# A change to a kernel

A Trainium2 kernel in Tile. Each change is traced through the code before it is run; then its result is given, and at the end why.

## The inputs

From the reference program:

~~~python
D_MODEL = 1024
BATCH = 1
SEQ = 2048
DEPTH = 1
HEAD_DIM = 64
FOX_HEADS = 8
SB_HEADS = 4
POOL_GROUPS = 4
POOL_WINDOWS = (2, 4, 8, 16)
POOL_GROUP_DIM = 64
FOX_W = FOX_HEADS * HEAD_DIM
SB_W = SB_HEADS * HEAD_DIM
POOL_W = POOL_GROUPS * POOL_GROUP_DIM
D_MIX = FOX_W + POOL_W + SB_W
Q_BLOCK = 128
EPS = 1e-6
NEG = -1e30
IN_SPLITS = (
    FOX_W, FOX_W, FOX_W, FOX_W,
    FOX_HEADS,
    POOL_W, POOL_W,
    SB_W, SB_W, SB_W, SB_W,
)
D_IN = sum(IN_SPLITS)
kernel_name = "hybrid_fox_pool_stickbreak_parallel_heads"
_drawn_inputs = setup_inputs
def setup_inputs(seed: int = 0) -> dict:
    key = jax.random.key(seed)
    ks = jax.random.split(key, 10)
    x = jax.random.normal(ks[0], (BATCH, SEQ, D_MODEL), jnp.float32)
    norm_g = 1.0 + 0.02 * jax.random.normal(ks[1], (DEPTH, D_MODEL), jnp.float32)
    w_in = jax.random.normal(ks[2], (DEPTH, D_MODEL, D_IN), jnp.float32) * D_MODEL ** -0.5
    b_f = jax.random.uniform(ks[3], (DEPTH, FOX_HEADS), jnp.float32, 1.0, 4.0)
    q_norm_g = 1.0 + 0.02 * jax.random.normal(ks[4], (DEPTH, HEAD_DIM), jnp.float32)
    k_norm_g = 1.0 + 0.02 * jax.random.normal(ks[5], (DEPTH, HEAD_DIM), jnp.float32)
    w_pool = jax.random.normal(ks[6], (DEPTH, POOL_GROUPS, POOL_GROUP_DIM, POOL_GROUP_DIM), jnp.float32) * POOL_GROUP_DIM ** -0.5
    pool_scale = 1.0 + 0.02 * jax.random.normal(ks[7], (DEPTH, POOL_W), jnp.float32)
    w_out = jax.random.normal(ks[8], (DEPTH, D_MIX, D_MODEL), jnp.float32) * D_MIX ** -0.5
    return {"x": x, "norm_g": norm_g, "w_in": w_in, "b_f": b_f, "q_norm_g": q_norm_g,
            "k_norm_g": k_norm_g, "w_pool": w_pool, "pool_scale": pool_scale, "w_out": w_out}
def setup_inputs(seed=0):
    import zlib
    import numpy as np
    out = dict(_drawn_inputs(seed))
    spreads = {}
    factors = {'norm_g': 5.034, 'q_norm_g': 8.0, 'k_norm_g': 8.0, 'pool_scale': 8.0}
    for name, (base, spread) in spreads.items():
        noise = np.random.default_rng([zlib.crc32(name.encode()), seed]).standard_normal(out[name].shape)
        drawn = base * np.exp(spread * noise) if base else spread * noise
        out[name] = __import__('jax').numpy.asarray(drawn.astype(out[name].dtype))
    for name, factor in factors.items():
        out[name] = (out[name] * factor).astype(out[name].dtype)
    return out
~~~

## The kernel

This version passes the check below.

~~~python
import math
from contextlib import ExitStack
import concourse.bass as bass
import concourse.tile as tile
from concourse import mybir
from concourse._compat import with_exitstack
from concourse.masks import make_identity
F32 = mybir.dt.float32
F16 = mybir.dt.float16
BF16 = mybir.dt.bfloat16
AF = mybir.ActivationFunctionType
ALU = mybir.AluOpType
AX = mybir.AxisListType
PSUM = bass.MemoryType.PSUM
DRAM = bass.MemoryType.DRAM
P = 128
KT = 8
D = 1024
HD = 64
NH = 4
EPS = 1e-6
HS = 1024.0
WS = 32768.0
QS = 4096.0
PS = 16384.0
BS = 1024.0
NEG = -2.0 ** 120
LB = 5
LEAD = 10
DEPTH = 3
TB = 5
PB = 5
FHIA = "sv"
FHIB = "v"
FLO = "gg"
SHI = "sv"
SLO = "gg"
SA = "v"
LX = 3
PAT = [9, 9, 10, 10, 11, 11, 12, 12, 13, 13, 14, 14, 15, 15, 15, 15]
XTRA = 32
LEAD0 = 8
LEADS = {}
VB = 5
GB = 1
XD = 8
HQ = "yyyyyyyy"
HF = 3
LAH = (1, 1, 1, 1, 1)
XB = 2
HPX = (0, 0, 0, 0, 0)
QB4 = "y"
QW = "y"
QPARK = "s"
QLX = "s"
QGAT = "s"
QCD = "g"
QSPR = "s"
QMIX = "y"
QOL = "s"
QOR = "s"
QOUT = "y"
PN = 4
MN = 2
ML = 1
OA = 1
IA = (1,)
IB = (0, 15)
IS = (0, 15)
IO = (0,)
M1 = 2
M2 = 1
M3 = 3
M4 = 1
HOOK = 3
X1 = 1
X0 = 2
PBK = 5
CU0 = 3
RO0 = 6
LTA = (16, 16, 20)
LTB = (16, 16, 20)
LTS = (10, 10, 10)
KB = 5
QB = 1
QNB = 1
QTB = 3
WINDOWS = (2, 4, 8, 16)
@with_exitstack
def hybrid(ctx: ExitStack, tc, xN, w_in, w_out, ng, b_f, qg, kg, w_pool, p_scale, bands, out):
    nc = tc.nc
    v, s, g, t, sy = nc.vector, nc.scalar, nc.gpsimd, nc.tensor, nc.sync
    S = xN.shape[0]
    NT = S // P
    CH = min(1024, S)
    const = ctx.enter_context(tc.tile_pool(name="const", bufs=1))
    wpl = ctx.enter_context(tc.tile_pool(name="wpl", bufs=KT))
    big = ctx.enter_context(tc.tile_pool(name="big", bufs=1))
    xp = ctx.enter_context(tc.tile_pool(name="xp", bufs=2))
    at = ctx.enter_context(tc.tile_pool(name="at", bufs=2))
    sm = ctx.enter_context(tc.tile_pool(name="sm", bufs=3))
    pj = ctx.enter_context(tc.tile_pool(name="pj", bufs=3, space=PSUM))
    ps = ctx.enter_context(tc.tile_pool(name="ps", bufs=2, space=PSUM))
    po = ctx.enter_context(tc.tile_pool(name="po", bufs=1, space=PSUM))
    def pick(pattern, k):
        return {"v": v, "g": g, "s": s}[pattern[k % len(pattern)]]
    def dq(k):
        return {"y": sy, "s": s, "g": g}[k]
    dr = ctx.enter_context(tc.tile_pool(name="dr", bufs=1, space=DRAM))
    mix = [dr.tile([P, D], F32, name=f"mix{j}", tag=f"mix{j}") for j in range(NT)]
    gat = [dr.tile([P, D], F32, name=f"gat{j}", tag=f"gat{j}") for j in range(NT)]
    xTd = [dr.tile([P, 2, KT, P], F16, name=f"xTd{j}", tag=f"xTd{j}") for j in range(NT)]
    cd = [dr.tile([8, P], F32, name=f"cd{j}", tag=f"cd{j}") for j in range(NT)]
    s.preload_act_table_set("natural_log_exp_and_others")
    ident = const.tile([P, P], F32, name="ident")
    make_identity(nc, ident)
    ones = const.tile([P, P], F32, name="ones")
    g.memset(ones, 1.0)
    tri = const.tile([P, P], F32, name="tri")
    g.affine_select(tri, ones, [[-1, P]], ALU.is_ge, 0.0, base=0, channel_multiplier=1)
    id16 = const.tile([P, P], BF16, name="id16")
    g.tensor_copy(id16, ident)
    zero = at.tile([P, P], BF16, name="zero", tag="oa")
    g.memset(zero, 0.0)
    cmask = const.tile([P, P], BF16, name="cmask")
    g.affine_select(cmask, zero, [[1, P]], ALU.is_ge, NEG, base=0, channel_multiplier=-1)
    ngt = const.tile([P, KT], F32, name="ngt")
    bft = const.tile([P, 8], F32, name="bft")
    qgt = const.tile([P, HD], F32, name="qgt")
    kgt = const.tile([P, HD], F32, name="kgt")
    gain = const.tile([P, HD], F32, name="gain")
    gmax = const.tile([P, 1], F32, name="gmax")
    ginv = const.tile([P, 1], F32, name="ginv")
    c1 = const.tile([P, 1], F32, name="c1")
    c1i = const.tile([P, 1], F32, name="c1i")
    def gains():
        v.tensor_tensor(gain, qgt, kgt, ALU.mult)
        v.tensor_reduce(gmax, gain, AX.X, ALU.max, apply_absolute_value=True)
        v.tensor_scalar(gmax, gmax, 1e-20, None, ALU.max, ALU.bypass)
        v.reciprocal(ginv, gmax)
        v.tensor_scalar(gain, gain, ginv[:, 0:1], None, ALU.mult, ALU.bypass)
        v.tensor_scalar(c1, gmax, 1.0 / (8.0 * QS * QS), None, ALU.mult, ALU.bypass)
        v.reciprocal(c1i, c1)
    tiny = const.tile([P, 1], F32, name="tiny")
    g.memset(tiny, 1e-30)
    nsum = const.tile([P, 8], F32, name="nsum")
    g.memset(nsum, 0.0)
    def rsqrt(y, a, n, tag):
        l_ = sm.tile([P, n], F32, name=f"l_{tag}", tag=f"rs{n}")
        s.activation(l_, a, AF.Ln)
        s.activation(y, l_, AF.Exp, scale=-0.5)
        q_ = sm.tile([P, n], F32, name=f"q_{tag}", tag=f"rs{n}")
        v.tensor_tensor(q_, y, y, ALU.mult)
        v.tensor_tensor(q_, q_, a, ALU.mult)
        v.tensor_scalar(q_, q_, -0.5, 1.5, ALU.mult, ALU.add)
        v.tensor_tensor(y, y, q_, ALU.mult)
    class Weights:
        def __init__(self, name, src, c0, widths, gains):
            self.name, self.src, self.c0, self.widths, self.gains = name, src, c0, widths, gains
            self.n = sum(widths)
            self.fa = const.tile([P, KT * len(widths)], F32, name=f"fa{name}")
            self.nf = KT * len(widths)
        def raw(self, kt, a, what):
            c = self.c0 + sum(self.widths[:a])
            wr = xp.tile([P, self.widths[a]], F32, name=f"{what}{self.name}_{kt}_{a}", tag="raw", bufs=LX)
            dq(QW).dma_start(wr, self.src[kt * P:(kt + 1) * P, c:c + self.widths[a]])
            return wr
        def measure(self, kt):
            for a, n in enumerate(self.widths):
                wr = self.raw(kt, a, "wm")
                junk = at.tile([P, n], BF16, name=f"jk{self.name}_{kt}_{a}", tag="pp", bufs=PB)
                acc = self.fa[:, a * KT + kt:a * KT + kt + 1]
                s.activation(junk, wr, AF.Square, scale=ngt[:, kt:kt + 1] if self.gains else 1.0, accum_out=acc)
        def scale(self):
            nm = self.name
            fs = sm.tile([P, 2], F32, name=f"fs{nm}", tag="fs", bufs=1)
            g.memset(fs, 0.0)
            v.tensor_reduce(fs[:, 0:1], self.fa[:, 0:self.nf], AX.X, ALU.add)
            pb = ps.tile([P, 1024], F32, name=f"pb{nm}", tag="sp")
            t.matmul(pb[:, 0:2], ones, fs, start=True, stop=True)
            sw = const.tile([P, 1], F32, name=f"sw{nm}")
            s.activation(sw, pb[:, 0:1], AF.Ln, bias=tiny[:, 0:1])
            s.activation(sw, sw, AF.Exp, scale=-0.5)
            v.tensor_scalar(sw, sw, WS, None, ALU.mult, ALU.bypass)
            iw = const.tile([P, 1], F32, name=f"iw{nm}")
            v.reciprocal(iw, sw)
            ks = const.tile([P, KT], F32, name=f"ks{nm}")
            if self.gains:
                v.tensor_scalar(iw, iw, 1.0 / HS, None, ALU.mult, ALU.bypass)
                v.tensor_scalar(ks, ngt, sw[:, 0:1], None, ALU.mult, ALU.bypass)
            else:
                v.tensor_copy(ks, sw.broadcast_to([P, KT]))
            self.ks, self.iw, self.sw = ks, iw, sw
        def load(self, into):
            self.w = []
            for kt in range(KT):
                row = []
                for a, n in enumerate(self.widths):
                    wr = self.raw(kt, a, "wr")
                    wt = into(kt, a)
                    sc = self.ks[:, kt:kt + 1]
                    s.activation(wt[:, 0, :], wr, AF.Copy, scale=sc)
                    v.scalar_tensor_tensor(wt[:, 1, :], wr, sc, wt[:, 0, :], ALU.mult, ALU.subtract)
                    row.append(wt)
                self.w.append(row)
                yield kt
        def slots(self, kt, a):
            if a:
                return const.tile([P, 2, self.widths[a]], F16, name=f"w{self.name}_{kt}_{a}")
            return wpl.tile([P, 2, self.widths[a]], F16, name=f"w{self.name}_{kt}", tag="w")
        def fetch(self, kt):
            n = self.widths[0]
            if kt == 0:
                self.held = big.tile([P, KT, n], F32, name="held", tag="aux")
                self.heldf = at.tile([P, KT, self.widths[1]], F32, name="heldf", tag="qn", bufs=QNB)
                s.dma_start(self.heldf, self.src[:, self.c0 + n:self.c0 + self.n].rearrange("(k p) c -> p k c", p=P))
                self.raw = lambda kt, a, what: self.heldf[:, kt] if a else self.held[:, kt]
            sy.dma_start(self.held[:, kt], self.src[kt * P:(kt + 1) * P, self.c0:self.c0 + n])
        def weigh(self, kt, eng):
            held = self.held[:, kt]
            junk = at.tile([P, self.widths[0]], BF16, name=f"jh_{kt}", tag="pp", bufs=PB)
            acc = self.fa[:, kt:kt + 1]
            if eng is s:
                s.activation(junk, held, AF.Square, scale=ngt[:, kt:kt + 1], accum_out=acc)
            else:
                v.tensor_tensor_reduce(junk, held, held, self.g2[:, kt:kt + 1], 0.0, ALU.mult, ALU.add, acc)
        def weigh_few(self):
            self.g2 = sm.tile([P, KT], F32, name="g2", tag="g2", bufs=1)
            v.tensor_tensor(self.g2, ngt, ngt, ALU.mult)
            jf = sm.tile([P, KT, 8], F32, name="jf", tag="jf", bufs=1)
            v.tensor_tensor(jf, self.heldf, ngt.unsqueeze(2).broadcast_to([P, KT, 8]), ALU.mult)
            v.tensor_tensor(jf, jf, jf, ALU.mult)
            v.tensor_reduce(self.fa[:, KT:KT + 1], jf, AX.XY, ALU.add)
    def project(psum, x, w, a, c0, n):
        for kt in range(KT):
            wt = w.w[kt][a]
            for i, (xa, wa) in enumerate(((0, 0), (0, 1), (1, 0))):
                t.matmul(psum, x[:, xa, kt, :], wt[:, wa, c0:c0 + n], start=(kt == 0 and i == 0), stop=(kt == KT - 1 and i == 2))
            yield
    def together(gens, extra=None):
        for kt in range(KT):
            if extra:
                next(extra)
            for gen in gens:
                next(gen)
                yield
    def pairs16(hi, lo, src, scale):
        s.activation(hi, src, AF.Copy, scale=scale)
        v.scalar_tensor_tensor(lo, src, scale, hi, ALU.mult, ALU.subtract)
    def rows_of(j):
        xn = xp.tile([P, D], F32, name=f"xn{j}", tag="raw", bufs=LX)
        sy.dma_start(xn, xN[j * P:(j + 1) * P, :])
        return xn
    def squares(j, xn):
        junk = at.tile([P, D], BF16, name=f"xj{j}", tag="pp", bufs=PB)
        ssq = sm.tile([P, 1], F32, name=f"ssq{j}", tag="ssq")
        s.activation(junk, xn, AF.Square, accum_out=ssq)
        return ssq
    def unit_of(j, ssq):
        v.tensor_scalar(ssq, ssq, 1.0 / D, EPS, ALU.mult, ALU.add)
        r = sm.tile([P, 1], F32, name=f"r{j}", tag="r")
        rsqrt(r, ssq, 1, f"x{j}")
        v.tensor_scalar(r, r, HS, None, ALU.mult, ALU.bypass)
        return r
    def make_x(j, rows=None):
        if rows is None:
            xn = rows_of(j)
            rows = xn, unit_of(j, squares(j, xn))
        xn, r = rows
        return transpose_rows(xn, r, f"x{j}", j)
    def transpose_rows(src, scale, tag, park=None):
        pp = at.tile([P, 2 * D], F16, name=f"pp{tag}", tag="pp", bufs=PB)
        pairs16(pp[:, 0:D], pp[:, D:2 * D], src, scale[:, 0:1])
        x = xp.tile([P, 2, KT, P], F16, name=f"xT{tag}", tag="xT", bufs=XB)
        sy.dma_start_transpose(x.rearrange("p a k t -> p (a k) t"), pp)
        if park is not None:
            keep_x(park, x)
        return x
    def keep_x(j, x):
        dq(QPARK).dma_start(xTd[j], x)
    def load_x(j, ph):
        x = xp.tile([P, 2, KT, P], F16, name=f"xT{ph}{j}", tag="xT", bufs=XB)
        dq(QLX).dma_start(x, xTd[j])
        return x
    def chunks(base):
        c0 = base
        while c0 < S:
            e = min(S, (c0 // CH + 1) * CH)
            yield c0, e
            c0 = e
    def scores(h, qT, Kc, c0, c1_, tag, mask):
        sp = ps.tile([P, 1024], F32, name=f"sp{tag}", tag="sp")
        off = c0 % CH
        b = c0
        while b < c1_:
            e = min(c1_, (b // 512 + 1) * 512)
            m_ = mask and b == c0
            for a in range(2):
                t.matmul(sp[:, b - c0 + off:e - c0 + off], qT[:, a * NH + h, :], Kc[b // 512][:, h, b % 512:b % 512 + e - b], start=(a == 0), stop=(a == 1 and not m_))
            if m_:
                t.matmul(sp[:, off:off + P], id16, cmask, start=False, stop=True)
            b = e
        return sp[:, off:off + c1_ - c0]
    def split_t(p32, n, tag, hi_eng, lo_eng):
        pp = at.tile([P, 2 * CH], F16, name=f"pp{tag}", tag="pp", bufs=PB)
        hi, lo = pp[:, 0:n], pp[:, n:2 * n]
        if hi_eng is s:
            s.copy(hi, p32)
        else:
            hi_eng.tensor_copy(hi, p32)
        lo_eng.tensor_tensor(lo, p32, hi, ALU.subtract)
        tt = at.tile([P, 2 * CH // P, P], F16, name=f"tt{tag}", tag="tt", bufs=TB)
        sy.dma_start_transpose(tt[:, :2 * n // P, :], pp[:, :2 * n])
        return tt
    def pv(o, h, parts, Vc):
        first = True
        for n_, (c0, c1_, tt) in enumerate(parts):
            nb = (c1_ - c0) // P
            for b in range(nb):
                jj = c0 // P + b
                vt = Vc[jj // 4][:, jj % 4, h, :]
                last = n_ == len(parts) - 1 and b == nb - 1
                t.matmul(o[:, 0:P], tt[:, b, :], vt, start=first, stop=False)
                t.matmul(o[:, 0:HD], tt[:, nb + b, :], vt[:, 0:HD], start=False, stop=last)
                first = False
    def heads(ap):
        return ap.rearrange("p (h d) -> p h d", h=NH)
    def stacks(tag, j, qsrc, ksrc, sc, Kc):
        qs = at.tile([P, 2, NH, P], F16, name=f"qs{tag}", tag="qs", bufs=QB)
        ks = at.tile([P, NH, P], F16, name=f"ks{tag}", tag="ks")
        qh, ql = qs[:, 0, :, 0:HD], qs[:, 0, :, HD:P]
        pairs16(ks[:, :, 0:HD], ks[:, :, HD:P], heads(ksrc), sc)
        pairs16(qh, ql, heads(qsrc), sc)
        v.tensor_copy(qs[:, 1, :, HD:P], qh)
        v.tensor_copy(qs[:, 1, :, 0:HD], ql)
        qT = at.tile([P, 2 * NH, P], F16, name=f"qT{tag}", tag="qT", bufs=QTB)
        if j % 4 == 3:
            Kc[j // 4] = big.tile([P, NH, 512], F16, name=f"K{tag}", tag="K", bufs=KB)
        o_ = (j % 4) * P
        sy.dma_start_transpose(Kc[j // 4][:, :, o_:o_ + P], ks.rearrange("p h d -> p (h d)"))
        sy.dma_start_transpose(qT, qs.rearrange("p a h d -> p (a h d)"))
        return qT
    def values(ph, i, j, Vc, src):
        if i % 4 == 0:
            Vc[j // 4] = big.tile([P, 4, NH, P], F16, name=f"V{ph}_{i}", tag="V", bufs=VB)
        vt = Vc[j // 4][:, j % 4, :, :]
        pairs16(vt[:, :, 0:HD], vt[:, :, HD:P], heads(src), 1.0 / WS)
    ring = [0]
    def keep_gate(ph, i, j, src, iw, c):
        if ph == "p" or ph == "s" and i > 2:
            gt = phases[3].spare(2 + ring[0] % 5)
            ring[0] += 1
        else:
            gt = at.tile([P, 256], F32, name=f"gt{ph}_{i}", tag="gt", bufs=GB)
        s.activation(gt, src, AF.Copy, scale=iw[:, 0:1])
        dq(QGAT).dma_start(gat[j][:, c:c + 256], gt)
    class Fox:
        def __init__(self, ph, w, cols):
            self.ph, self.w, self.cols = ph, w, cols
            self.first = ph == "a"
            self.col = 0 if self.first else 256
            self.Vc = {}
            self.ctx = {}
            self.late = None
        def start(self):
            ph = self.ph
            self.Kc = {}
            self.negc = big.tile([P, NH, S], F32, name=f"negc{ph}", tag="aux")
            iw = self.w.iw
            self.i2 = const.tile([P, 1], F32, name=f"i2{ph}")
            v.tensor_scalar(self.i2, iw, iw[:, 0:1], 1.0 / HD, ALU.mult, ALU.mult)
            self.iq = const.tile([P, 1], F32, name=f"iq{ph}")
            v.tensor_scalar(self.iq, iw, QS, None, ALU.mult, ALU.bypass)
            self.iv = const.tile([P, 1], F32, name=f"iv{ph}")
            v.tensor_scalar(self.iv, iw, WS, None, ALU.mult, ALU.bypass)
        def x(self, i):
            j = NT - 1 - i
            return make_x(j) if self.first else load_x(j, self.ph)
        def forget(self, i, j, x, cff):
            pf = pj.tile([P, 512], F32, name=f"pf{i}", tag="pj")
            for _ in project(pf[:, 0:8], x, self.w, 1, cff, 8):
                pass
            return pf, self.logs(i, pf)
        def logs(self, i, pf, scale=None):
            u = sm.tile([P, 8], F32, name=f"u{i}", tag="u")
            v.scalar_tensor_tensor(u, pf[:, 0:8], (self.w.iw if scale is None else scale)[:, 0:1], bft, ALU.mult, ALU.add)
            e = sm.tile([P, 8], F32, name=f"e{i}", tag="e")
            s.activation(e, u, AF.Abs)
            s.activation(e, e, AF.Exp, scale=-1.0)
            w1 = sm.tile([P, 8], F32, name=f"w1{i}", tag="w1")
            v.tensor_scalar(w1, e, 1.0, None, ALU.add, ALU.bypass)
            lw = sm.tile([P, 8], F32, name=f"lw{i}", tag="lw")
            s.activation(lw, w1, AF.Ln)
            v.scalar_tensor_tensor(w1, w1, 1.0, e, ALU.subtract, ALU.subtract)
            v.tensor_tensor(lw, lw, w1, ALU.subtract)
            v.tensor_scalar(u, u, -1.0, 0.0, ALU.mult, ALU.max)
            nl = sm.tile([P, 8], F32, name=f"nl{i}", tag="nl")
            v.tensor_tensor(nl, lw, u, ALU.add)
            v.tensor_scalar(nl, nl, c1i[:, 0:1], None, ALU.mult, ALU.bypass)
            return nl
        def cumulate(self, i, j, pf, nl):
            t.matmul(pf[:, 64:72], tri, nl, start=True, stop=False)
            t.matmul(pf[:, 64:72], ones, nsum, start=False, stop=True)
            v.tensor_tensor(nsum, nsum, nl, ALU.add)
            cn = sm.tile([P, 8], F32, name=f"cn{i}", tag="cn")
            v.tensor_copy(cn, pf[:, 64:72])
            return pf, cn
        def rows(self, i, j, pf, cn):
            t.transpose(pf[0:8, 128:256], cn, ident)
            cr = sm.tile([8, P], F32, name=f"cr{i}", tag="cr")
            v.tensor_copy(cr, pf[0:8, 128:256])
            dq(QCD).dma_start(cd[j], cr)
        def begin(self, xn):
            self.pf0 = po.tile([P, 512], F32, name="pf0", tag="o")
            self.both = ps.tile([P, 1024], F32, name="pqkv0", tag="sp")
            xt = ps.tile([P, 1024], F32, name="xt0", tag="sp")
            for kt in range(KT):
                t.transpose(xt[:, kt * P:(kt + 1) * P], xn[:, kt * P:(kt + 1) * P], ident)
            self.xg = at.tile([P, KT, P], F32, name="xg0", tag="tt", bufs=TB)
            v.tensor_tensor(self.xg, xt.rearrange("p (k b) -> p k b", k=KT), ngt.unsqueeze(2).broadcast_to([P, KT, P]), ALU.mult)
        def direct(self, kt):
            w = self.w
            edge = dict(start=kt == 0, stop=kt == KT - 1)
            t.matmul(self.pf0[:, 0:8], self.xg[:, kt], w.heldf[:, kt], **edge)
            for c in (0, 512):
                t.matmul(self.both[:, c:c + 512], self.xg[:, kt], w.held[:, kt, c:c + 512], **edge)
        def rescale(self, r):
            rr = sm.tile([P, 1], F32, name="r0", tag="r0", bufs=1)
            v.tensor_scalar(rr, r, 1.0 / HS, None, ALU.mult, ALU.bypass)
            f0 = sm.tile([P, 1], F32, name="f0", tag="f0", bufs=1)
            v.tensor_scalar(f0, r, self.w.sw[:, 0:1], None, ALU.mult, ALU.bypass)
            self.qkv0 = at.tile([P, 1024], F32, name="qkv0", tag="L", bufs=LB)
            s.activation(self.qkv0[:, 0:512], self.both[:, 0:512], AF.Copy, scale=f0[:, 0:1])
            s.activation(self.qkv0[:, 512:1024], self.both[:, 512:1024], AF.Copy, scale=f0[:, 0:1])
            self.late = (self.pf0, self.logs(0, self.pf0, rr), 0)
        def opened(self):
            j = NT - 1
            pqk, pvg = self.qkv0[:, 0:512], self.qkv0[:, 512:1024]
            self.ctx[0] = self.normed(0, j, pqk)
            values(self.ph, 0, j, self.Vc, pvg[:, 0:256])
            keep_gate(self.ph, 0, j, pvg[:, 256:512], self.w.iw, 0)
        def belated(self, n):
            if self.late and n == CU0:
                pf, nl, i = self.late
                self.pfc = self.cumulate(i, NT - 1 - i, pf, nl)
            elif self.late and n == RO0:
                i = self.late[2]
                self.rows(i, NT - 1 - i, *self.pfc)
                self.spread(NT - 1 - i)
                self.late = None
        def spread(self, j):
            h0 = 0 if self.first else NH
            blk = slice(j * P, (j + 1) * P)
            dq(QSPR).dma_start(self.negc[:, :, blk], cd[j][h0:h0 + NH, :].partition_broadcast(P))
        def proj(self, i, x):
            ph, w = self.ph, self.w
            j = NT - 1 - i
            cq, cv, cff = self.cols
            h0 = 0 if self.first else NH
            if self.first and i == 0:
                for _ in range(16):
                    yield
                return
            pqk = pj.tile([P, 512], F32, name=f"pqk{ph}_{i}", tag="pj")
            if i in (IA if self.first else IB):
                pvg = pj.tile([P, 512], F32, name=f"pvg{ph}_{i}", tag="pj")
                extra = None
                if cff is not None:
                    pf = pj.tile([P, 512], F32, name=f"pf{i}", tag="pj")
                    extra = project(pf[:, 0:8], x, w, 1, cff, 8)
                n = 0
                for _ in together([project(pqk, x, w, 0, cq, 512), project(pvg, x, w, 0, cv, 512)], extra):
                    n += 1
                    self.belated(n)
                    yield
                if cff is not None:
                    nl = self.logs(i, pf)
                    self.late = (pf, nl, i)
                self.ctx[i] = self.normed(i, j, pqk)
                if cff is None:
                    self.spread(j)
                values(ph, i, j, self.Vc, pvg[:, 0:256])
                keep_gate(ph, i, j, pvg[:, 256:512], w.iw, h0 * HD)
                return
            if cff is not None:
                pf, nl = self.forget(i, j, x, cff)
            n = 0
            for _ in project(pqk, x, w, 0, cq, 512):
                n += 1
                self.belated(n)
                yield
            if cff is not None:
                pf, cn = self.cumulate(i, j, pf, nl)
            qT = self.normed(i, j, pqk)
            pvg = pj.tile([P, 512], F32, name=f"pvg{ph}_{i}", tag="pj")
            n = 0
            for _ in project(pvg, x, w, 0, cv, 512):
                n += 1
                if n == 3 and cff is not None:
                    self.rows(i, j, pf, cn)
                yield
            self.spread(j)
            values(ph, i, j, self.Vc, pvg[:, 0:256])
            keep_gate(ph, i, j, pvg[:, 256:512], w.iw, h0 * HD)
            self.ctx[i] = qT
        def normed(self, i, j, pqk):
            ph = self.ph
            qn = at.tile([P, 512], F32, name=f"qn{ph}_{i}", tag="qn", bufs=QNB)
            s.activation(qn, pqk, AF.Square)
            ss = sm.tile([P, 8], F32, name=f"ss{ph}_{i}", tag="ss")
            v.tensor_reduce(ss, qn.rearrange("p (h d) -> p h d", d=HD), AX.X, ALU.add)
            v.tensor_scalar(ss, ss, self.i2[:, 0:1], EPS, ALU.mult, ALU.add)
            f = sm.tile([P, 8], F32, name=f"f{ph}_{i}", tag="f")
            rsqrt(f, ss, 8, f"qk{ph}_{i}")
            v.tensor_scalar(f, f, self.iq[:, 0:1], None, ALU.mult, ALU.bypass)
            v.tensor_tensor(qn.rearrange("p (h d) -> p h d", d=HD), pqk.rearrange("p (h d) -> p h d", d=HD),
                            f.unsqueeze(2).broadcast_to([P, 2 * NH, HD]), ALU.mult)
            g.tensor_tensor(heads(qn[:, 256:512]), heads(qn[:, 256:512]), gain.unsqueeze(1).broadcast_to([P, NH, HD]), ALU.mult)
            return stacks(f"{ph}_{i}", j, qn[:, 0:256], qn[:, 256:512], 1.0, self.Kc)
        def qk(self, i, h):
            ph, negc = self.ph, self.negc
            j = NT - 1 - i
            qT = self.ctx[i]
            cs = list(chunks(j * P))
            n_ = len(cs)
            mm = sm.tile([P, 2], F32, name=f"mm{ph}_{i}_{h}", tag="mm")
            ls = []
            for a, (c0, c1_) in enumerate(cs):
                tag = f"{ph}_{i}_{h}_{a}"
                sp = scores(h, qT, self.Kc, c0, c1_, tag, a == 0)
                lt = at.tile([P, CH], F32, name=f"L{tag}", tag="L", bufs=LB)
                lt = lt[:, :c1_ - c0]
                v.tensor_tensor_reduce(lt, sp, negc[:, h, c0:c1_], c1[:, 0:1], 4 * NEG if a == 0 else mm[:, a - 1:a],
                                       ALU.add, ALU.max, mm[:, a:a + 1])
                ls.append(lt)
            nm = sm.tile([P, 1], F32, name=f"nm{ph}_{i}_{h}", tag="nm")
            v.tensor_scalar(nm, mm[:, n_ - 1:n_], -1.0, math.log(PS), ALU.mult, ALU.add)
            la = sm.tile([P, 2], F32, name=f"la{ph}_{i}_{h}", tag="la")
            parts = []
            for a, (c0, c1_) in enumerate(cs):
                s.activation(ls[a], ls[a], AF.Exp, bias=nm[:, 0:1], accum_out=la[:, a:a + 1])
                tt = split_t(ls[a], c1_ - c0, f"{ph}_{i}_{h}_{a}", pick(FHIA if ph == "a" else FHIB, h + a), pick(FLO, h + a))
                parts.append((c0, c1_, tt))
            if n_ == 2:
                v.tensor_tensor(la[:, 0:1], la[:, 0:1], la[:, 1:2], ALU.add)
            rl = sm.tile([P, 1], F32, name=f"rl{ph}_{i}_{h}", tag="rl", bufs=6)
            v.reciprocal(rl, la[:, 0:1])
            v.tensor_tensor(rl, rl, self.iv, ALU.mult)
            return parts, rl
        def pv(self, i, h, parts, rl):
            j = NT - 1 - i
            if h == 0:
                self.om = at.tile([P, 256], F32, name=f"om{self.ph}_{i}", tag="om")
            self.finish(self.om, h, parts, rl, f"{self.ph}_{i}_{h}")
            if h == NH - 1:
                c = self.col
                dq(QMIX).dma_start(mix[j][:, c:c + 256], self.om)
        def finish(self, om, h, parts, scale, tag):
            o = po.tile([P, 512], F32, name=f"o{tag}", tag="o")
            pv(o, h, parts, self.Vc)
            oa = at.tile([P, HD], F32, name=f"oa{tag}", tag="oa")
            s.activation(oa, o[:, 0:HD], AF.Copy, scale=scale[:, 0:1])
            v.scalar_tensor_tensor(om[:, h * HD:(h + 1) * HD], o[:, HD:P], scale[:, 0:1], oa, ALU.mult, ALU.add)
    class Stick(Fox):
        def __init__(self, w):
            self.ph, self.w = "s", w
            self.Vc, self.ctx, self.late = {}, {}, None
            self.first = False
            self.col = 768
        def start(self):
            iw = self.w.iw
            self.Kc = {}
            self.c2 = const.tile([P, 1], F32, name="c2")
            v.tensor_scalar(self.c2, iw, iw[:, 0:1], WS * WS / 8.0, ALU.mult, ALU.mult)
            self.nc2 = const.tile([P, 1], F32, name="nc2")
            v.tensor_scalar(self.nc2, self.c2, -1.0, None, ALU.mult, ALU.bypass)
            self.io = const.tile([P, 1], F32, name="io")
            v.tensor_scalar(self.io, iw, WS / PS, None, ALU.mult, ALU.bypass)
        def proj(self, i, x):
            w = self.w
            j = NT - 1 - i
            pqk = pj.tile([P, 512], F32, name=f"pqks_{i}", tag="pj")
            if i in IS:
                pvg = pj.tile([P, 512], F32, name=f"pvgs_{i}", tag="pj")
                yield from together([project(pqk, x, w, 0, 0, 512), project(pvg, x, w, 0, 512, 512)])
            else:
                yield from project(pqk, x, w, 0, 0, 512)
            qT = stacks(f"s_{i}", j, pqk[:, 0:256], pqk[:, 256:512], 1.0 / WS, self.Kc)
            if i not in IS:
                pvg = pj.tile([P, 512], F32, name=f"pvgs_{i}", tag="pj")
                yield from project(pvg, x, w, 0, 512, 512)
            values("s", i, j, self.Vc, pvg[:, 0:256])
            keep_gate("s", i, j, pvg[:, 256:512], w.iw, 768)
            self.ctx[i] = qT
        def qk(self, i, h):
            j = NT - 1 - i
            qT = self.ctx[i]
            parts = []
            rprev = None
            for a, (c0, c1_) in enumerate(chunks(j * P)):
                tag = f"s_{i}_{h}_{a}"
                n = c1_ - c0
                sp = scores(h, qT, self.Kc, c0, c1_, tag, False)
                beta = at.tile([P, CH], F32, name=f"be{tag}", tag="L", bufs=LB)
                s.activation(beta[:, :n], sp, AF.Sigmoid, scale=self.c2[:, 0:1])
                rr = at.tile([P, CH + 1], F32, name=f"rr{tag}", tag="L", bufs=LB)
                gg = rr[:, 1:n + 1]
                s.activation(gg, sp, AF.Sigmoid, scale=self.nc2[:, 0:1])
                if a == 0:
                    g.affine_select(beta[:, 0:P], beta[:, 0:P], [[1, P]], ALU.is_gt, 0.0, base=0, channel_multiplier=-1)
                    g.affine_select(gg[:, 0:P], gg[:, 0:P], [[1, P]], ALU.is_gt, 1.0, base=0, channel_multiplier=-1)
                if rprev is None:
                    g.memset(rr[:, 0:1], PS)
                    init = PS
                else:
                    g.tensor_copy(rr[:, 0:1], rprev)
                    init = rprev
                v.tensor_tensor_scan(gg, gg, gg, init, ALU.mult, ALU.bypass)
                rprev = rr[:, n:n + 1]
                pick(SA, h + a).tensor_tensor(beta[:, :n], beta[:, :n], rr[:, 0:n], ALU.mult)
                tt = split_t(beta[:, :n], n, tag, pick(SHI, h + a), pick(SLO, h + a))
                parts.append((c0, c1_, tt))
            return parts, self.io
    class Pool:
        ph = "p"
        def __init__(self, w):
            self.w = w
            self.px = {}
        def x(self, i):
            return load_x(NT - 1 - i, "p")
        def fetch(self):
            self.bt = self.aux[:, 8192:10240].rearrange("p (a k b) -> p a k b", a=4, k=4)
            self.wpt = self.aux[:, 10240:10752].bitcast(F32).rearrange("p (a b) -> p a b", a=2)
            self.pst = self.aux[:, 10752:11264].bitcast(F32)
            dq(QB4).dma_start(self.aux[:, 8192:10240].rearrange("p (a b) -> p a b", a=16), bands)
            dq(QB4).dma_start(self.wpt, w_pool)
            dq(QB4).dma_start(self.pst, p_scale.partition_broadcast(P))
        def start(self):
            iw = self.w.iw
            v.tensor_scalar(self.pst, self.pst, iw[:, 0:1], WS / BS, ALU.mult, ALU.mult)
        def proj(self, i, x):
            w = self.w
            j = NT - 1 - i
            pp = pj.tile([P, 512], F32, name=f"pp_{i}", tag="pj")
            n = 0
            for _ in project(pp, x, w, 0, 0, 512):
                n += 1
                if n == PN and i > 0:
                    self.pool(i - 1)
                elif n == MN and i > ML:
                    self.mixp(i - 1 - ML)
                yield
            o_ = 11264 + 512 * (i % 3)
            pxh, pxl = self.aux[:, o_:o_ + 256], self.aux[:, o_ + 256:o_ + 512]
            pairs16(pxh, pxl, pp[:, 0:256], 1.0 / WS)
            keep_gate("p", i, j, pp[:, 256:512], w.iw, 512)
            self.px[i] = (pxh, pxl)
        def spare(self, k):
            o_ = 12800 + 512 * k
            return self.aux[:, o_:o_ + 512].bitcast(F32)
        def pool(self, i):
            pxh, pxl = self.px[i]
            if i:
                prh, prl = self.px[i - 1]
                terms = ((pxh, 0), (pxl, 0), (prh, 1), (prl, 1))
            else:
                terms = ((pxh, 2), (pxl, 2), (pxh, 3))
            pw = pj.tile([P, 512], F32, name=f"pw_{i}", tag="pj")
            for k in range(4):
                o_ = (k % 2) * HD
                dst = pw[o_:o_ + HD, (k // 2) * P:(k // 2) * P + P]
                kc = slice(k * HD, (k + 1) * HD)
                for n, (px, b) in enumerate(terms):
                    t.matmul(dst, px[:, kc], self.bt[:, b, k, :], start=n == 0, stop=n == len(terms) - 1)
            s.copy(self.spare(i % 2), pw[:, 0:256])
        def mixp(self, i):
            j = NT - 1 - i
            pws = self.spare(i % 2)
            py = pj.tile([P, 512], F32, name=f"py_{i}", tag="pj")
            for k in range(2):
                t.matmul(py[:, k * P:(k + 1) * P], pws[:, k * P:(k + 1) * P], self.wpt[:, k, :], start=True, stop=True)
            ym = at.tile([P, 256], F32, name=f"ym_{i}", tag="om")
            v.tensor_tensor(ym, py[:, 0:256], self.pst, ALU.mult)
            dq(QMIX).dma_start(mix[j][:, 512:768], ym)
    class Out:
        ph = "o"
        def __init__(self, w):
            self.w = w
            self.sc = {}
        def start(self):
            pass
        def x(self, i):
            j = NT - 1 - i
            mt = xp.tile([P, D], F32, name=f"mt_{i}", tag="raw", bufs=LX)
            dq(QOL).dma_start(mt, mix[j])
            gt = at.tile([P, D], F32, name=f"go_{i}", tag="L", bufs=LB)
            dq(QOL).dma_start(gt, gat[j])
            sg = at.tile([P, D], F32, name=f"sg_{i}", tag="L", bufs=LB)
            s.activation(sg, gt, AF.Sigmoid)
            g.tensor_tensor(mt, mt, gt, ALU.mult)
            mx = sm.tile([P, 1], F32, name=f"mx_{i}", tag="mx")
            v.tensor_tensor(mt, mt, sg, ALU.mult)
            v.tensor_reduce(mx, mt, AX.X, ALU.max, apply_absolute_value=True)
            v.tensor_scalar(mx, mx, 1e-30, None, ALU.max, ALU.bypass)
            inv = sm.tile([P, 1], F32, name=f"inv_{i}", tag="inv")
            v.reciprocal(inv, mx)
            v.tensor_scalar(inv, inv, WS, None, ALU.mult, ALU.bypass)
            un = sm.tile([P, 1], F32, name=f"un_{i}", tag="un", bufs=4)
            v.reciprocal(un, inv)
            v.tensor_tensor(un, un, self.w.iw, ALU.mult)
            self.sc[i] = un
            return transpose_rows(mt, inv, f"m{i}")
        def proj(self, i, x):
            j = NT - 1 - i
            xn = at.tile([P, D], F32, name=f"xr_{i}", tag="L", bufs=LB)
            dq(QOR).dma_start(xn, xN[j * P:(j + 1) * P, :])
            un = self.sc.pop(i)
            if i in IO:
                prs = [pj.tile([P, 512], F32, name=f"pr_{i}_{k}", tag="pj") for k in range(2)]
                yield from together([project(prs[k], x, self.w, 0, k * 512, 512) for k in range(2)])
            for k in range(2):
                if i in IO:
                    pr = prs[k]
                else:
                    pr = pj.tile([P, 512], F32, name=f"pr_{i}_{k}", tag="pj")
                    yield from project(pr, x, self.w, 0, k * 512, 512)
                c = slice(k * 512, (k + 1) * 512)
                v.scalar_tensor_tensor(xn[:, c], pr, un[:, 0:1], xn[:, c], ALU.mult, ALU.add)
            dq(QOUT).dma_start(out[j * P:(j + 1) * P, :], xn)
    ws = [Weights("a", w_in, 0, [1024, 8], True), Weights("b", w_in, 1032, [1024], True),
          Weights("s", w_in, 2056, [1024], True),
          Weights("p", w_in, 3080, [512], True), Weights("o", w_out, 0, [1024], False)]
    phases = [Fox("a", ws[0], (0, 512, 0)), Fox("b", ws[1], (0, 512, None)), Stick(ws[2]), Pool(ws[3]), Out(ws[4])]
    def load_weights(n):
        w = ws[n]
        if n == 3:
            aux = big.tile([P, 16384], F16, name="auxp", tag="aux")
            phases[3].aux = aux
            wp = aux[:, 0:8192].rearrange("p (k a n) -> p k a n", k=KT, a=2)
            for _ in w.load(lambda kt, a: wp[:, kt]):
                pass
            phases[3].fetch()
        else:
            for _ in w.load(w.slots):
                pass
    NA = 3
    SEG = (16, 16, 16, 8, 16)
    units = [(n, i) for n in range(2) for i in range(NT)]
    for i in range(NT):
        units.append((2, i))
        units += [(3, p) for p in range(NT) if PAT[p] == i * 16 // NT]
    units += [(4, i) for i in range(NT)]
    at_seg = [0]
    for n, i in units:
        at_seg.append(at_seg[-1] + SEG[n])
    xs = {}
    made = [0]
    def need_x(u):
        while made[0] <= min(u, len(units) - 1):
            n, i = units[made[0]]
            with tc.high_priority(offset=HPX[n]):
                xs[made[0]] = phases[n].x(i)
            made[0] += 1
    def tail():
        if ML:
            phases[3].mixp(NT - 2)
        yield
        phases[3].pool(NT - 1)
        yield
        yield
        phases[3].mixp(NT - 1)
        yield
    def with_tail(gen):
        tl = tail()
        for n, _ in enumerate(gen):
            if n % 3 == 1:
                next(tl, 0)
            yield
    def projections():
        for u, (n, i) in enumerate(units):
            need_x(u + (2 if units[u + 2:u + 3] == [(4, 0)] and OA else LAH[n]))
            if i == 0 and n:
                phases[n].start()
            gen = phases[n].proj(i, xs.pop(u))
            yield from with_tail(gen) if (n, i) == (4, 0) else gen
            if i == NT - 1 and n < 3:
                load_weights((1, 2, 4)[n])
            if n == 2 and i == 1:
                load_weights(3)
    def opening():
        w, ph = ws[0], phases[0]
        w.nf = KT + 1
        last, prev = NT - 1, NT - 2
        with tc.manual_schedule():
            x0 = rows_of(last)
            s.dma_start(ngt, ng)
            for kt in range(KT):
                w.fetch(kt)
                if kt == X1:
                    x1 = rows_of(prev)
            s.dma_start(bft, b_f.partition_broadcast(P))
            s.dma_start(qgt, qg.partition_broadcast(P))
            s.dma_start(kgt, kg.partition_broadcast(P))
            s0 = squares(last, x0)
            ph.begin(x0)
            w.weigh(0, s)
            w.weigh_few()
            r0 = unit_of(last, s0)
            w.weigh(1, s)
            s1 = squares(prev, x1)
            w.weigh(2, v)
            w.weigh(3, s)
            r1 = unit_of(prev, s1)
            w.weigh(4, v)
            xs[1] = transpose_rows(x1, r1, f"x{prev}")
            w.weigh(5, s)
            w.weigh(6, v)
            w.weigh(7, s)
            gains()
            for kt in range(KT):
                if kt == PBK:
                    w.scale()
                ph.direct(kt)
            if PBK == KT:
                w.scale()
            ph.start()
            for kt in w.load(w.slots):
                if kt == HOOK:
                    ph.rescale(r0)
        ph.opened()
        keep_x(prev, xs[1])
        xs[0] = make_x(last, (x0, r0))
        made[0] = 2
    stream = projections()
    done = [0]
    def advance(k):
        while done[0] <= k:
            if next(stream, 0) == 0:
                done[0] = 1 << 30
                return
            done[0] += 1
    pending = []
    def drain(n):
        while len(pending) > n:
            ph_, i_, h_, parts, sc = pending.pop(0)
            ph_.pv(i_, h_, parts, sc)
    plan = [(n, i) for n in range(NA) for i in range(NT)]
    done_at = [at_seg[units.index(u) + 1] for u in plan]
    goal = [done_at[min(k + 1, len(plan) - 1)] + LEADS.get(k, (LTA, LTB, LTS)[k // NT][k % NT - NT] if k % NT >= NT - 3 else LEAD) for k in range(len(plan))]
    goal[-1] = at_seg[units.index((4, 0))] + XTRA
    jobs = {}
    for m, (n, i0) in enumerate(((0, M1), (1, M2), (1, M3), (2, M4)), 1):
        for kt in range(KT + 1):
            jobs.setdefault((n, min(NT - 1, i0 + kt + 2 * (kt == KT))), []).append((m, kt))
    with tc.manual_schedule(engines={mybir.EngineType.PE}):
        opening()
        for k, (n, i) in enumerate(plan):
            ph = phases[n]
            base = max(done_at[k], goal[k - 1] if k else done_at[0] + LEAD0)
            advance(base)
            for h in range(NH):
                pending.append((ph, i, h, *ph.qk(i, h)))
                advance(base + (goal[k] - base) * (h + 1) // NH)
                drain(DEPTH)
            ph.ctx.pop(i)
            for m, kt in jobs.get((n, i), ()):
                if kt < KT:
                    ws[m].measure(kt)
                else:
                    ws[m].scale()
        while pending:
            advance(done[0] + XD)
            drain(len(pending) - 1)
        advance(at_seg[-1])
def _bands():
    import numpy as np
    cur, prev, first = (np.zeros((P, 4, P), np.float32) for _ in range(3))
    for k, w in enumerate(WINDOWS):
        for q in range(P):
            cur[q:min(P, q + w), k, q] = 1.0 / w
            prev[:max(0, q + w - P), k, q] = 1.0 / w
            n = min(P - q, w)
            first[q:q + n, k, q] = np.float32(1.0) / np.float32(n)
            cur[q, k, q] -= 1.0
            first[q, k, q] -= 1.0
    cur, prev, first = cur * np.float32(BS), prev * np.float32(BS), first * np.float32(BS)
    hi = first.astype(np.float16)
    lo = (first - hi.astype(np.float32)).astype(np.float16)
    return np.concatenate([cur.astype(np.float16), prev.astype(np.float16), hi, lo], axis=1)
def _columns():
    import numpy as np
    r = np.arange
    fq, fk, fv, fg, ff = (r(0, 512), r(512, 1024), r(1024, 1536), r(1536, 2048), r(2048, 2056))
    px, pg = r(2056, 2312), r(2312, 2568)
    sb = r(2568, 3592)
    a, b = slice(0, 256), slice(256, 512)
    return np.concatenate([fq[a], fk[a], fv[a], fg[a], ff, fq[b], fk[b], fv[b], fg[b], sb, px, pg])
def kernel(**inputs):
    import numpy as np
    import concourse.bacc as bacc
    from concourse.bass_utils import run_bass_kernel_spmd
    a = {k: np.asarray(x) for k, x in inputs.items()}
    S = a["x"].shape[1]
    w_pool = np.zeros((P, 2, P), np.float32)
    for k in range(4):
        o_ = k % 2 * HD
        w_pool[o_:o_ + HD, k // 2, o_:o_ + HD] = a["w_pool"][0][k]
    arrays = {
        "xN": a["x"][0, ::-1],
        "w_in": a["w_in"][0][:, _columns()],
        "w_out": a["w_out"][0],
        "ng": a["norm_g"][0].reshape(KT, P).T,
        "b_f": a["b_f"][0],
        "qg": a["q_norm_g"][0],
        "kg": a["k_norm_g"][0],
        "w_pool": w_pool,
        "p_scale": a["pool_scale"][0],
        "bands": _bands(),
    }
    nc = bacc.Bacc("TRN2", target_bir_lowering=False, num_devices=1)
    feed, args = {}, []
    for name, arr in arrays.items():
        arr = np.ascontiguousarray(arr)
        feed[f"in_{name}_dram"] = arr
        args.append(nc.dram_tensor(f"in_{name}_dram", arr.shape, mybir.dt.from_np(arr.dtype), kind="ExternalInput").ap())
    args.append(nc.dram_tensor("out_0_dram", (S, D), F32, kind="ExternalOutput").ap())
    with tile.TileContext(nc) as tc:
        hybrid(tc, *args)
    r = run_bass_kernel_spmd(nc, [feed], core_ids=[0])
    return r.results[0]["out_0_dram"][::-1].reshape(1, S, D)
~~~

## The check

Each version is built for the chip and then run in the instruction-level simulator with its race detector on. The run must end, and the outputs must be finite and agree with the reference within bounds. A version can fail by a data race, a semaphore race, a deadlock, NaN or inf, wrong values, a read of memory that it has not written, or a refusal by the build. The simulator fills memory that was never written with NaN and refuses most reads of bytes that still belong to an earlier tile. Tile gives a tile its slot at its first write; tiles of one tag take their slots in the order in which the code first writes them, while other ready work may be reordered; a deadlock over slots is found when the kernel is built.

## Change 1, to the kernel above

~~~diff
--- before.py
+++ after.py
@@ -72,12 +72,13 @@
 M2 = 1
 M3 = 3
 M4 = 1
-HOOK = 3
+HOOK = 4
+HOOK2 = 7
 X1 = 1
 X0 = 2
 PBK = 5
-CU0 = 3
-RO0 = 6
+CU0 = 6
+RO0 = 10
 LTA = (16, 16, 20)
 LTB = (16, 16, 20)
 LTS = (10, 10, 10)
@@ -218,7 +219,7 @@
             sy.dma_start(self.held[:, kt], self.src[kt * P:(kt + 1) * P, self.c0:self.c0 + n])
         def weigh(self, kt, eng):
             held = self.held[:, kt]
-            junk = at.tile([P, self.widths[0]], BF16, name=f"jh_{kt}", tag="pp", bufs=PB)
+            junk = pj.tile([P, self.widths[0]], BF16, name=f"jh_{kt}", tag="pj") if eng is s else at.tile([P, self.widths[0]], BF16, name=f"jh_{kt}", tag="pp", bufs=PB)
             acc = self.fa[:, kt:kt + 1]
             if eng is s:
                 s.activation(junk, held, AF.Square, scale=ngt[:, kt:kt + 1], accum_out=acc)
@@ -808,6 +809,7 @@
             r0 = unit_of(last, s0)
             w.weigh(1, s)
             s1 = squares(prev, x1)
+            gains()
             w.weigh(2, v)
             w.weigh(3, s)
             r1 = unit_of(prev, s1)
@@ -816,7 +818,6 @@
             w.weigh(5, s)
             w.weigh(6, v)
             w.weigh(7, s)
-            gains()
             for kt in range(KT):
                 if kt == PBK:
                     w.scale()
@@ -827,10 +828,12 @@
             for kt in w.load(w.slots):
                 if kt == HOOK:
                     ph.rescale(r0)
-        ph.opened()
-        keep_x(prev, xs[1])
-        xs[0] = make_x(last, (x0, r0))
-        made[0] = 2
+                    ph.opened()
+                if kt == HOOK2:
+                    keep_x(prev, xs[1])
+                    xs[0] = make_x(last, (x0, r0))
+                    made[0] = 2
+                    need_x(2)
     stream = projections()
     done = [0]
     def advance(k):
~~~

### Trace

1. Hunks in order.
 a. Constants: `HOOK` 3 to 4, new `HOOK2 = 7`, `CU0` 3 to 6, `RO0` 6 to 10. The last two are compared with `n` in `belated`, which drives `nsum`, `cd` and `negc`.
 b. `weigh`: when `eng is s`, `junk` becomes a BF16 `[P, 1024]` tile of PSUM pool `pj`, tag "pj", 3 slots. Otherwise it stays in tag "pp".
 c. `gains()` moves from after `w.weigh(7, s)` to after `squares(prev, x1)`.
 d. `ph.opened()` moves into the load loop at `kt == HOOK`, inside `tc.manual_schedule()`. `keep_x`, `make_x` and `made[0] = 2` move to `kt == HOOK2`, with a new `need_x(2)`. Tags touched include qn, qs, ks, qT, K, V, gt, xT, raw, pp.

2. Hunk b, space. 1024 BF16 elements are 2048 bytes, exactly one bank, the same as `[P, 512]` F32. The `s` calls are kt 0, 1, 3, 5 and 7, five tiles over three slots. Each has a single writer and no reader, so each slot frees after its ACTIVATE. No other "pj" tile is live in the opening: `pf0` uses "o", while `both` and `xt` use "sp". Slots close.

3. Hunk b, legality. ScalarE would write a 2-byte dtype to a static PSUM address. The Trainium skill's PSUM page says a write starting in PSUM must have a 4-byte dtype, and that the back end's verifier checks it at static addresses. On the chip, such a write would only damage unused junk, and `accum_out` goes to SBUF. So there is no value fault, but a refusal is possible if that verifier is part of the build. It would come after Tile's scheduling, unless the builder itself tests the dtype when the instruction is made; the printed lines do not show such a test.

4. Hunk c. `gains` reads `qgt` and `kgt`, whose DMAs are issued on `s` before `s0 = squares(...)`. VectorE waits on those loads, and none of them depends on VectorE. `c1i` is ready earlier for `logs`. This closes.

5. Hunk d, the load loop. `load` is a generator: for each kt it emits a=0 and a=1, then does `yield kt`. The `kt == 4` body therefore runs after rows 0 to 4 and before rows 5, 6 and 7. `fetch` replaced `raw` with `self.heldf[:, kt] if a else self.held[:, kt]`, so rows 5 to 7 still read `held` and `heldf`. Do the tiles first written in `opened` share a slot with either of them?

6. `held` is tag "aux". `ph.start()` makes `negc` with tag "aux", but `opened` never writes it. `negc` is first written in `spread`, during proj(1), after the load. No conflict there.

7. `heldf = at.tile([P, KT, self.widths[1]], F32, name="heldf", tag="qn", bufs=QNB)` with `QNB = 1`. `opened` calls `normed(0, j, pqk)`, whose first lines are `qn = at.tile([P, 512], F32, ..., tag="qn", bufs=QNB)` and `s.activation(qn, pqk, AF.Square)`. That is one slot for two tiles. The write to `qn` needs `heldf` released, and the release depends on all its accessors. These include `s.activation(wt[:, 0, :], wr, AF.Copy, scale=sc)` and the VectorE subtraction for a=1 at kt 5, 6 and 7.

8. Can those reads go first? They stand later in the code than the `qn` Square, the copies on the same ScalarE, inside `with tc.manual_schedule():` with no engine restriction. The outer block names only PE; this one covers every engine, so ScalarE keeps code order. The Square waits for `heldf`'s release; the release waits for the kt=5 copy; the copy stands behind the Square. The cycle closes at the first trip past HOOK. In the earlier code `opened()` followed the whole load, so every reader of `heldf` came before it.

9. Hunk d, `need_x(2)`. "xT" has 2 slots: xs[1], then xs[0], then xs[2]. proj(0) never reads xs[0], because its branch only yields, so the slot frees after `keep_x(last, ...)`. xs[2] can take it without waiting for proj(1). "raw" has 3 slots for x0, x1 and x2. At kt=7 all rows are already emitted. No second cycle here.

10. Hunk a. proj(1) is in `IA = (1,)`, so `together` yields 16 times. `belated` meets n=6 (cumulate 0) and n=10 (rows 0, spread 15, late None). Then `self.late = (pf, nl, 1)`. proj(2) is not in `IA`, so its loop over `project(pqk, ...)` gives n = 1 to 8. n=6 cumulates unit 1, and n=10 never comes. So `rows(1, ...)` and `spread(14)` never run.

11. The consequence of step 10: `cd[14]` and the 128 columns of `negc` from 14*128 stay unwritten, while `qk(1, h)` reads `negc[:, h, 1792:2048]`. `late` also survives, so proj(3) to proj(15) each add unit 1's `nl` to `nsum` again at n=6. This would be a read of bytes that still belong to `held`, with wrong cumulative sums besides. It is certain too, but it appears only when the program runs. With `RO0 = 6` the loop of 8 did reach it.

12. Weighing. Two faults are certain from the printed lines: the slot cycle on "qn", and the missing spread of block 14. The cycle is met while Tile assigns slots, before any simulation, so it ranks first. The narrow PSUM write could bring a refusal instead if the dtype is tested when the instruction is created. The forecast is that the build stops on a deadlock over the single "qn" slot.

Verdict before the run: it deadlocks (chance of passing: 3 in 100).

### Result

The version deadlocked.

~~~text
DeadlockException: Deadlock detected!
Tile fss_9196 (needed by I-9197, InstMemset from kernel.py::178) is waiting for a slot of tag 'fs' of pool 'sm' (bufs=1); all of that tag's slots are held by fsb_4871.
Tile qna_0_379 (needed by I-380, InstActivation from kernel.py::510) is waiting for a slot of tag 'qn' of pool 'at' (bufs=1); all of that tag's slots are held by heldf_192.
If the tiles on a line above must be live at the same time, raise bufs= for their tag or give some of them another tag.
  line 930, in kernel: with tile.TileContext(nc) as tc:
~~~

## Trying a fix

Steps 7 and 8 hold: `qna_0_379` is the Square's `qn` at I-380, and `heldf_192` holds the single slot. `fss_9196` behind `fsb_4871` is likely downstream. The repair needs separate slots, so `heldf` goes to "om". Steps 10 and 11 need `RO0` at most 8.

~~~diff
--- before.py
+++ after.py
@@ -79,5 +79,5 @@
 PBK = 5
 CU0 = 6
-RO0 = 10
+RO0 = 8
 LTA = (16, 16, 20)
 LTB = (16, 16, 20)
@@ -214,5 +214,5 @@
             if kt == 0:
                 self.held = big.tile([P, KT, n], F32, name="held", tag="aux")
-                self.heldf = at.tile([P, KT, self.widths[1]], F32, name="heldf", tag="qn", bufs=QNB)
+                self.heldf = at.tile([P, KT, self.widths[1]], F32, name="heldf", tag="om")
                 s.dma_start(self.heldf, self.src[:, self.c0 + n:self.c0 + self.n].rearrange("(k p) c -> p k c", p=P))
                 self.raw = lambda kt, a, what: self.heldf[:, kt] if a else self.held[:, kt]
~~~

`heldf` takes 256 bytes of a 1024-byte "om" slot, first written again in `pv`, after the load, so no space is added. With `RO0 = 8` both loops reach `rows`: block 15 arrives at yield 24, before `qk(0, 0)` after yield 25, and block 14 at yield 40, before `qk(1, 0)` after yield 43. The remaining risk is the BF16 junk that ScalarE writes to PSUM, which the check may refuse. Chance of passing: 79 in 100.

The patched version was refused by the build.

~~~text
DOES NOT COMPILE: (Activation: I-224)Source Kernel "kernel:"File "kernel.py",line 225 [INTERNAL_ERROR] [NCC_IBIR311] Only Matmult and Memset instructions can write BF16 outputs to PSUM
[cut]
~~~

### A second try, on top of the first

The first fault is gone: scheduling now ends, and the back end's verifier shows the fault of step 3, hidden until then. It names Activation I-224 at line 225, the `AF.Square` in `weigh`, and refuses its BF16 output in PSUM. The changed `junk` line placed that BF16 tile in `pj`; the Trainium skill's PSUM page asks for 4-byte writes there. One kt has 1024 outputs, which is 4096 bytes in F32 and two banks, while a "pj" slot is one. A repair that keeps the junk in a "pj" slot must supply F32 junk of at most 512 columns, hence two Squares per kt, each with its own sum column. Kt 0, 1, 3, 5, 7 give (kt + 1) // 2 = 0 to 4, so the second halves take columns 9 to 13 of the sixteen in `fa`, and `nf` becomes 14. This keeps the junk in PSUM, as the change meant.

~~~diff
--- before.py
+++ after.py
@@ -220,9 +220,11 @@
         def weigh(self, kt, eng):
             held = self.held[:, kt]
-            junk = pj.tile([P, self.widths[0]], BF16, name=f"jh_{kt}", tag="pj") if eng is s else at.tile([P, self.widths[0]], BF16, name=f"jh_{kt}", tag="pp", bufs=PB)
-            acc = self.fa[:, kt:kt + 1]
             if eng is s:
-                s.activation(junk, held, AF.Square, scale=ngt[:, kt:kt + 1], accum_out=acc)
+                for b, k in enumerate((kt, KT + 1 + (kt + 1) // 2)):
+                    junk = pj.tile([P, 512], F32, name=f"jh_{kt}_{b}", tag="pj")
+                    s.activation(junk, held[:, b * 512:(b + 1) * 512], AF.Square, scale=ngt[:, kt:kt + 1], accum_out=self.fa[:, k:k + 1])
             else:
+                junk = at.tile([P, self.widths[0]], BF16, name=f"jh_{kt}", tag="pp", bufs=PB)
+                acc = self.fa[:, kt:kt + 1]
                 v.tensor_tensor_reduce(junk, held, held, self.g2[:, kt:kt + 1], 0.0, ALU.mult, ALU.add, acc)
         def weigh_few(self):
@@ -791,5 +793,5 @@
     def opening():
         w, ph = ws[0], phases[0]
-        w.nf = KT + 1
+        w.nf = KT + 6
         last, prev = NT - 1, NT - 2
         with tc.manual_schedule():
~~~

Every ScalarE output in `pj` is now F32 and fills one bank, so the refused write is gone. Ten junk tiles pass through three slots, each freed by its only writer. Columns 0 to 7, 8 and 9 to 13 are all written before `scale` sums fourteen, so nothing unwritten is read. The risk left is a fault in the moved `opened` and `need_x(2)` that shows only when the program runs; no count above points to one. Chance of passing: 86 in 100.

The patched version passed the check.

The last run confirms that the slots close and that the verifier accepts the F32 junk; the patched version was not run on a chip. The patch cures the fault. It gives up part of the rise of `RO0` and adds five Squares. No run tested `RO0 = 8` alone, so the need for it rests on the code. Returning the ScalarE junk to "pp" in SBUF is another place to mend, but it drops that hunk.

## Why change 1 failed

Under `with tc.manual_schedule():`, which names no engine, ScalarE keeps code order, and a single slot is handed on only after every reader of its tile has run. A call placed inside the load loop must therefore not first write a tile that needs the slot of one which later trips still read, where those reads stand behind that write on its engine or wait for work that does. The first message shows that the slot was held; that the blocked readers are the later a=1 copies is read from the code. Before the change, `ph.opened()` stood after the load loop, so every reader of `heldf` came first.

The second run showed another fault. The back end's verifier lets only Matmult and Memset write BF16 outputs to PSUM, so an ACTIVATE there needs a 4-byte output. Before the change that junk lay in SBUF, in tag "pp". Damage to unused junk would not have mattered to the values, but the rule goes by the output's dtype, not by its use.

On a chip. The build stops while the instructions are being ordered, so no program exists and nothing reaches a chip.

The trace in hindsight. The forecast was right. Steps 7 and 8 decided the first result, and the message bears out the fixed order that step 8 assumed for `manual_schedule`.

Step 3 decided the second: the verifier is part of the build, and its refusal came after Tile's scheduling, as the step said it would.

Steps 10 and 11 name a further fault that no run showed: the first build stopped before it, and both patched versions have `RO0 = 8`, which the eight-trip loop of proj(2) reaches. By the code, the missing order would show even earlier than step 11 says: with `RO0 = 10` the spread of block 15 comes at yield 26, while `qk(0, 0)` is emitted after yield 25.

To carry over. When a call is moved into a loop under a fixed instruction order, list the tiles it writes first and check that each can get a slot of its tag. If all the slots are held, at least one must come free without waiting for a reader in a later trip that stands behind the new write. When a trip threshold such as `RO0` is raised, compare it with the shortest loop that must reach it and with the first reader of what it triggers. When a scratch tile moves to PSUM, check its dtype as well as its size, even if nothing reads it.
